# Start points of the state-space chunk pipeline relative to the paired projection stream

A Trainium2 kernel in Tile, reviewed for correctness before it was run.

## The reference

~~~python
import math
import jax, jax.numpy as jnp
from jax import lax
import numpy as np
D_MODEL = 1024
BATCH = 1
SEQ = 1024
DEPTH = 1
ATT_HEADS = 16
ATT_KV_HEADS = 2
ATT_HEAD_DIM = 64
ATT_WIDTH = ATT_HEADS * ATT_HEAD_DIM
KV_WIDTH = ATT_KV_HEADS * ATT_HEAD_DIM
WINDOW = 128
ATT_BLOCK = 128
REL_BUCKETS = 32
REL_MAX_DIST = 128
SG_GROUPS = 8
SG_CHUNK = 128
SG_WIDTH = 1024
SG_GROUP_DIM = SG_WIDTH // SG_GROUPS
SSM_WIDTH = 2 * D_MODEL
SSM_HEAD_DIM = 64
SSM_HEADS = SSM_WIDTH // SSM_HEAD_DIM
SSM_GROUPS = 4
SSM_STATE = 128
SSM_CONV = 4
SSM_CHUNK = 128
SSM_CONV_DIM = SSM_WIDTH + 2 * SSM_GROUPS * SSM_STATE
N_BRANCHES = 3
IN_SIZES = (ATT_WIDTH, KV_WIDTH, KV_WIDTH, ATT_WIDTH,
            SG_WIDTH, SG_WIDTH, SG_WIDTH,
            SSM_WIDTH, SSM_CONV_DIM, SSM_HEADS,
            N_BRANCHES * D_MODEL)
IN_COLS = sum(IN_SIZES)
EPS = 1e-6
kernel_name = "hybrid_swa_sgu_ssd_gated_merge"
def _split_points():
    return [int(v) for v in np.cumsum(np.array(IN_SIZES))[:-1]]
def rms_norm(x, g):
    xf = x.astype(jnp.float32)
    y = xf * lax.rsqrt(jnp.mean(xf * xf, axis=-1, keepdims=True) + EPS)
    return (y * g.astype(jnp.float32)).astype(x.dtype)
def t5_causal_bucket(dist):
    max_exact = REL_BUCKETS // 2
    dist_f = jnp.maximum(dist, 1).astype(jnp.float32)
    large = max_exact + (jnp.log(dist_f / max_exact) / math.log(REL_MAX_DIST / max_exact)
                         * (REL_BUCKETS - max_exact)).astype(jnp.int32)
    large = jnp.minimum(large, REL_BUCKETS - 1)
    return jnp.where(dist < max_exact, dist, large)
def sliding_window_attention(q, k, v, sinks, rel_bias):
    bsz, seq = q.shape[:2]
    nb = seq // ATT_BLOCK
    grp = ATT_HEADS // ATT_KV_HEADS
    qb = q.reshape(bsz, nb, ATT_BLOCK, ATT_KV_HEADS, grp, ATT_HEAD_DIM) * (ATT_HEAD_DIM ** -0.5)
    def band(t):
        tb = t.reshape(bsz, nb, ATT_BLOCK, ATT_KV_HEADS, ATT_HEAD_DIM)
        prev = jnp.pad(tb, ((0, 0), (1, 0), (0, 0), (0, 0), (0, 0)))[:, :-1]
        return jnp.concatenate([prev, tb], axis=2)
    kk, vv = band(k), band(v)
    logits = jnp.einsum('bnqkgd,bnskd->bnkgqs', qb, kk).astype(jnp.float32)
    qi = jnp.arange(ATT_BLOCK, dtype=jnp.int32)[:, None]
    kj = jnp.arange(2 * ATT_BLOCK, dtype=jnp.int32)[None, :]
    dist = qi + ATT_BLOCK - kj
    in_window = (dist >= 0) & (dist < WINDOW)
    key_exists = (jnp.arange(nb)[:, None] > 0) | (kj >= ATT_BLOCK)
    mask = in_window[None] & key_exists[:, None, :]
    bias = rel_bias.astype(jnp.float32)[t5_causal_bucket(jnp.maximum(dist, 0))]
    bias = jnp.transpose(bias, (2, 0, 1)).reshape(ATT_KV_HEADS, grp, ATT_BLOCK, 2 * ATT_BLOCK)
    logits = jnp.where(mask[None, :, None, None], logits + bias[None, None], -jnp.inf)
    sink = sinks.astype(jnp.float32).reshape(ATT_KV_HEADS, grp)[None, None, :, :, None, None]
    m = jnp.maximum(jnp.max(logits, axis=-1, keepdims=True), sink)
    p = jnp.exp(logits - m)
    p = p / (jnp.sum(p, axis=-1, keepdims=True) + jnp.exp(sink - m))
    out = jnp.einsum('bnkgqs,bnskd->bnqkgd', p.astype(vv.dtype), vv)
    return out.reshape(bsz, seq, ATT_WIDTH)
def chunked_spatial_gate(u, v, ln_g, ln_b, w_s, b_s):
    bsz, seq = u.shape[:2]
    nc = seq // SG_CHUNK
    vf = v.astype(jnp.float32)
    mu = jnp.mean(vf, axis=-1, keepdims=True)
    var = jnp.mean(jnp.square(vf - mu), axis=-1, keepdims=True)
    vn = ((vf - mu) * lax.rsqrt(var + EPS) * ln_g.astype(jnp.float32) + ln_b.astype(jnp.float32)).astype(v.dtype)
    vc = vn.reshape(bsz, nc, SG_CHUNK, SG_GROUPS, SG_GROUP_DIM)
    causal = jnp.tril(jnp.ones((SG_CHUNK, SG_CHUNK), dtype=bool))
    w = jnp.where(causal[None], w_s, jnp.zeros_like(w_s))
    mixed = jnp.einsum('gts,bcsgd->bctgd', w, vc) + jnp.transpose(b_s)[None, None, :, :, None]
    return u * mixed.reshape(bsz, seq, SG_WIDTH)
def causal_depthwise_conv(x, w, b):
    ch = x.shape[-1]
    y = lax.conv_general_dilated(x, w[:, None, :].astype(x.dtype), window_strides=(1,),
                                 padding=[(SSM_CONV - 1, 0)],
                                 dimension_numbers=('NWC', 'WIO', 'NWC'),
                                 feature_group_count=ch)
    return y + b
def ssd_mixer(z, xbc, dt_raw, conv_w, conv_b, dt_bias, a_log, d_skip, norm_g):
    bsz, seq = z.shape[:2]
    nc = seq // SSM_CHUNK
    hpg = SSM_HEADS // SSM_GROUPS
    L = SSM_CHUNK
    xbc = jax.nn.silu(causal_depthwise_conv(xbc, conv_w, conv_b))
    gn = SSM_GROUPS * SSM_STATE
    xs = xbc[..., :SSM_WIDTH]
    b_in = xbc[..., SSM_WIDTH:SSM_WIDTH + gn]
    c_in = xbc[..., SSM_WIDTH + gn:]
    dt = jax.nn.softplus(dt_raw.astype(jnp.float32) + dt_bias.astype(jnp.float32))
    a = -jnp.exp(a_log.astype(jnp.float32))
    x_heads = xs.astype(jnp.float32).reshape(bsz, seq, SSM_HEADS, SSM_HEAD_DIM)
    xdt = (x_heads * dt[..., None]).reshape(bsz, nc, L, SSM_GROUPS, hpg, SSM_HEAD_DIM)
    bc = b_in.astype(jnp.float32).reshape(bsz, nc, L, SSM_GROUPS, SSM_STATE)
    cc = c_in.astype(jnp.float32).reshape(bsz, nc, L, SSM_GROUPS, SSM_STATE)
    a_dt = (dt * a).reshape(bsz, nc, L, SSM_GROUPS, hpg).transpose(0, 3, 4, 1, 2)
    a_cs = jnp.cumsum(a_dt, axis=-1)
    causal = jnp.tril(jnp.ones((L, L), dtype=bool))
    seg = a_cs[..., :, None] - a_cs[..., None, :]
    decay_in = jnp.exp(jnp.where(causal, seg, -jnp.inf))
    cb = jnp.einsum('bclgn,bcsgn->bcgls', cc, bc)
    y_diag = jnp.einsum('bcgls,bgjcls,bcsgjp->bclgjp', cb, decay_in, xdt)
    decay_to_end = jnp.exp(a_cs[..., -1:] - a_cs)
    states = jnp.einsum('bcsgn,bgjcs,bcsgjp->bcgjpn', bc, decay_to_end, xdt)
    chunk_decay = jnp.exp(a_cs[..., -1])
    def carry_state(h, inp):
        dec, st = inp
        return h * dec[..., None, None] + st, h
    init = jnp.zeros((bsz, SSM_GROUPS, hpg, SSM_HEAD_DIM, SSM_STATE), jnp.float32)
    _, prev = lax.scan(carry_state, init, (jnp.moveaxis(chunk_decay, -1, 0), jnp.moveaxis(states, 1, 0)))
    prev = jnp.moveaxis(prev, 0, 1)
    y_off = jnp.einsum('bclgn,bcgjpn,bgjcl->bclgjp', cc, prev, jnp.exp(a_cs))
    y = (y_diag + y_off).reshape(bsz, seq, SSM_HEADS, SSM_HEAD_DIM) + d_skip.astype(jnp.float32)[:, None] * x_heads
    y = y.reshape(bsz, seq, SSM_WIDTH) * jax.nn.silu(z.astype(jnp.float32))
    yg = y.reshape(bsz, seq, SSM_GROUPS, SSM_WIDTH // SSM_GROUPS)
    yg = yg * lax.rsqrt(jnp.mean(yg * yg, axis=-1, keepdims=True) + EPS)
    y = yg.reshape(bsz, seq, SSM_WIDTH) * norm_g.astype(jnp.float32)
    return y.astype(z.dtype)
def hybrid_layer(x, w_in, g_pre, g_post, rel_bias, sinks, sg_ln_g, sg_ln_b, sg_w, sg_b,
                 conv_w, conv_b, dt_bias, a_log, d_skip, ssm_norm_g,
                 w_br_att, w_br_sg, w_br_ssm, w_out):
    bsz, seq = x.shape[:2]
    h = rms_norm(x, g_pre)
    proj = jnp.einsum('bsd,dc->bsc', h, w_in)
    (q, k, v, z_a, u, v_s, z_s, z_m, xbc, dt_raw, gate_logits) = jnp.split(proj, _split_points(), axis=-1)
    q = q.reshape(bsz, seq, ATT_HEADS, ATT_HEAD_DIM)
    k = k.reshape(bsz, seq, ATT_KV_HEADS, ATT_HEAD_DIM)
    v = v.reshape(bsz, seq, ATT_KV_HEADS, ATT_HEAD_DIM)
    y_att = sliding_window_attention(q, k, v, sinks, rel_bias) * jax.nn.silu(z_a)
    y_sg = chunked_spatial_gate(u, v_s, sg_ln_g, sg_ln_b, sg_w, sg_b) * jax.nn.silu(z_s)
    y_ssm = ssd_mixer(z_m, xbc, dt_raw, conv_w, conv_b, dt_bias, a_log, d_skip, ssm_norm_g)
    gates = jax.nn.sigmoid(gate_logits.reshape(bsz, seq, N_BRANCHES, D_MODEL))
    merged = (gates[:, :, 0] * (y_att @ w_br_att)
              + gates[:, :, 1] * (y_sg @ w_br_sg)
              + gates[:, :, 2] * (y_ssm @ w_br_ssm))
    out = merged @ w_out
    return x + rms_norm(out, g_post)
def setup_inputs(seed: int = 0) -> dict:
    key = jax.random.key(seed)
    ks = jax.random.split(key, 24)
    f32 = jnp.float32
    nrm = lambda k, shape, s: (jax.random.normal(k, shape, f32) * s)
    dt0 = jnp.exp(jax.random.uniform(ks[12], (DEPTH, SSM_HEADS), f32, math.log(1e-3), math.log(1e-1)))
    return {
        "x": nrm(ks[0], (BATCH, SEQ, D_MODEL), 1.0),
        "w_in": nrm(ks[1], (DEPTH, D_MODEL, IN_COLS), D_MODEL ** -0.5),
        "norm_pre": 1.0 + nrm(ks[2], (DEPTH, D_MODEL), 0.02),
        "norm_post": 1.0 + nrm(ks[3], (DEPTH, D_MODEL), 0.02),
        "rel_bias": nrm(ks[4], (REL_BUCKETS, ATT_HEADS), 0.5),
        "att_sinks": nrm(ks[5], (DEPTH, ATT_HEADS), 0.5),
        "sg_ln_g": 1.0 + nrm(ks[6], (DEPTH, SG_WIDTH), 0.02),
        "sg_ln_b": nrm(ks[7], (DEPTH, SG_WIDTH), 0.02),
        "sg_w": nrm(ks[8], (DEPTH, SG_GROUPS, SG_CHUNK, SG_CHUNK), SG_CHUNK ** -0.5),
        "sg_b": 1.0 + nrm(ks[9], (DEPTH, SG_GROUPS, SG_CHUNK), 0.02),
        "ssm_conv_w": nrm(ks[10], (DEPTH, SSM_CONV, SSM_CONV_DIM), SSM_CONV ** -0.5),
        "ssm_conv_b": nrm(ks[11], (DEPTH, SSM_CONV_DIM), 0.02),
        "ssm_dt_bias": dt0 + jnp.log(-jnp.expm1(-dt0)),
        "ssm_a_log": jnp.log(jax.random.uniform(ks[13], (DEPTH, SSM_HEADS), f32, 1.0, 16.0)),
        "ssm_d": 1.0 + nrm(ks[14], (DEPTH, SSM_HEADS), 0.02),
        "ssm_norm_g": 1.0 + nrm(ks[15], (DEPTH, SSM_WIDTH), 0.02),
        "w_br_att": nrm(ks[16], (DEPTH, ATT_WIDTH, D_MODEL), ATT_WIDTH ** -0.5),
        "w_br_sg": nrm(ks[17], (DEPTH, SG_WIDTH, D_MODEL), SG_WIDTH ** -0.5),
        "w_br_ssm": nrm(ks[18], (DEPTH, SSM_WIDTH, D_MODEL), SSM_WIDTH ** -0.5),
        "w_out": nrm(ks[19], (DEPTH, D_MODEL, D_MODEL), D_MODEL ** -0.5),
    }
def reference(x, w_in, norm_pre, norm_post, rel_bias, att_sinks, sg_ln_g, sg_ln_b, sg_w, sg_b,
              ssm_conv_w, ssm_conv_b, ssm_dt_bias, ssm_a_log, ssm_d, ssm_norm_g,
              w_br_att, w_br_sg, w_br_ssm, w_out):
    for layer in range(DEPTH):
        x = hybrid_layer(x, w_in[layer], norm_pre[layer], norm_post[layer], rel_bias,
                         att_sinks[layer], sg_ln_g[layer], sg_ln_b[layer], sg_w[layer], sg_b[layer],
                         ssm_conv_w[layer], ssm_conv_b[layer], ssm_dt_bias[layer], ssm_a_log[layer],
                         ssm_d[layer], ssm_norm_g[layer],
                         w_br_att[layer], w_br_sg[layer], w_br_ssm[layer], w_out[layer])
    return x
_first_inputs = setup_inputs
def setup_inputs(seed=0):
    import zlib
    import numpy as np
    out = dict(_first_inputs(seed))
    spreads = {}
    factors = {}
    for name, (base, spread) in spreads.items():
        noise = np.random.default_rng([zlib.crc32(name.encode()), seed]).standard_normal(out[name].shape)
        drawn = base * np.exp(spread * noise) if base else spread * noise
        out[name] = __import__('jax').numpy.asarray(drawn.astype(out[name].dtype))
    for name, factor in factors.items():
        out[name] = (out[name] * factor).astype(out[name].dtype)
    return out
_narrow_inputs = setup_inputs
def setup_inputs(seed=0):
    out = dict(_narrow_inputs(seed))
    wider = {'norm_post': 4.78,
     'att_sinks': 12.0,
     'sg_ln_g': 12.0,
     'sg_ln_b': 12.0,
     'sg_b': 9.56,
     'ssm_conv_b': 4.03,
     'ssm_d': 9.44,
     'ssm_norm_g': 5.35}
    for name, times in wider.items():
        mean = out[name].mean()
        out[name] = (mean + times * (out[name] - mean)).astype(out[name].dtype)
    return out
_drawn_inputs = setup_inputs
def setup_inputs(seed=0):
    import zlib
    import numpy as np
    out = dict(_drawn_inputs(seed))
    spreads = {}
    factors = {'att_sinks': 9.983, 'rel_bias': 3.633}
    for name, (base, spread) in spreads.items():
        noise = np.random.default_rng([zlib.crc32(name.encode()), seed]).standard_normal(out[name].shape)
        drawn = base * np.exp(spread * noise) if base else spread * noise
        out[name] = __import__('jax').numpy.asarray(drawn.astype(out[name].dtype))
    for name, factor in factors.items():
        out[name] = (out[name] * factor).astype(out[name].dtype)
    return out
~~~

## The kernel before

This version produced NaN or inf:

~~~text
NonfiniteError: x_dr_94 has 16384 nan elements, 25%
~~~

Parts that the change does not touch are left out, as marked.

~~~python
import math
from contextlib import ExitStack
import numpy as np
import concourse.bass as bass
import concourse.tile as tile
from concourse import mybir
from concourse.masks import make_identity
from concourse._compat import with_exitstack
F32 = mybir.dt.float32
F32R = mybir.dt.float32r
AF = mybir.ActivationFunctionType
ALU = mybir.AluOpType
AX = mybir.AxisListType
PSUM = bass.MemoryType.PSUM
DRAM = bass.MemoryType.DRAM
P = 128
S = 1024
D = 1024
NB = S // P
KT = D // P
EPS = 1e-6
NEG = -1e30
NGATE = 2
NPY = 2
OFF = {}
# ... lines 26 to 32 left out
def hybrid_kernel(ctx, tc, t, out):
    nc = tc.nc
    V, A, G, T = nc.vector, nc.scalar, nc.gpsimd, nc.tensor
    ctx.enter_context(tc.manual_schedule(engines={mybir.EngineType.PE}))
    const = ctx.enter_context(tc.tile_pool(name="const", bufs=1))
    dram = ctx.enter_context(tc.tile_pool(name="dram", bufs=1, space=DRAM))
    wp = ctx.enter_context(tc.tile_pool(name="wp", bufs=1))
    ps_mm = ctx.enter_context(tc.tile_pool(name="ps_mm", bufs=3, space=PSUM))
    ps_tr = ctx.enter_context(tc.tile_pool(name="ps_tr", bufs=2, space=PSUM))
    ac_open = ExitStack()
    ps_ac = ac_open.enter_context(tc.tile_pool(name="ps_ac", bufs=3, space=PSUM))
    def psum(pool, tag):
        return pool.tile([P, 512], F32, name="ps_" + tag, tag=tag)
    ident = const.tile([P, P], F32, name="ident")
    make_identity(nc, ident)
    mhalf_row = const.tile([P, 64], F32, name="mhalf_row")
# ... lines 49 to 53 left out
    bst = const.tile([P, NB, 4, 8], F32, name="bst")
    ssum = const.tile([P, 32], F32, name="ssum")
    acs, etot, dth, edec = (const.tile([P, NB, 32], F32, name=nm) for nm in ("acs", "etot", "dth", "edec"))
    y_dr = dram.tile([32, P, S], F32, name="y_dr")
    gate_dr = dram.tile([24, P, S], F32, name="gate_dr")
    acs_dr = dram.tile([2 * P, P], F32, name="acs_dr")
    v_dr = dram.tile([P, NB, P], F32, name="v_dr")
    vs_dr = dram.tile([P, NB, D], F32, name="vs_dr")
    rs_dr = dram.tile([32, P], F32, name="rs_dr")
    x_dr, z_dr = (dram.tile([4, NB, P, 4, P], F32, name=nm) for nm in ("x_dr", "z_dr"))
    bc_dr = dram.tile([4, NB, P, 2, P], F32, name="bc_dr")
    uz_dr = dram.tile([8, P, S], F32, name="uz_dr")
# ... lines 66 to 70 left out
    def load_w(src, pool=wp, bufs=3, eng=V):
        n = src.shape[-1]
        raw = pool.tile([P, n], F32, name="raw", tag="raw", bufs=bufs)
        nc.sync.dma_start(out=raw, in_=src)
        hi = pool.tile([P, n], F32R, name="whi", tag="whi", bufs=bufs)
        lo = pool.tile([P, n], F32R, name="wlo", tag="wlo", bufs=bufs)
# ... lines 77 to 97 left out
    def tc_unit(srcs, lhs, evac, n, mid=None, lead=False):
        def run(ws):
# ... lines 100 to 104 left out
            for tt, k0, k1 in plan:
# ... lines 106 to 108 left out
                for kt in range(k0, k1):
                    if mid is not None and kt == KT // 2:
                        mid(tt)
                    whi, wlo = ws[kt // per]
# ... lines 113 to 120 left out
    class Stream:
# ... lines 122 to 128 left out
        def _step(self):
            while True:
                if self.cur is None:
# ... lines 132 to 135 left out
                    self.cur, self.loaded = self.loaded, None
                if self.loaded is None and self.units:
                    self.loaded = self._load()
                c = next(self.cur, None)
# ... lines 140 to 155 left out
    class PairStream:
        AHEAD = 4
# ... lines 158 to 165 left out
        def _load(self, u, k):
            if u < len(self.units) and (u, k) not in self.raw:
                r = wp.tile([P, 1024], F32, name="raw", tag="raw", bufs=3)
# ... lines 169 to 172 left out
        def _sum(self, u, out, x, y, op):
# ... lines 174 to 178 left out
            else:
                b[out] = self.pool.tile([P, 512], F32, name="ts", bufs=2)
# ... lines 181 to 186 left out
        def _prepare(self, q):
            u, i = divmod(q, 7)
            self._second()
            if i == 0:
# ... lines 191 to 193 left out
                self._sum(u, "T2", "T3", "B11", ALU.add)
            elif i == 1:
                self._sum(u, "T1", "B12", "B11", ALU.subtract)
                self._load(u + 1, 0)
            elif i == 3:
                self._load(u + 1, 1)
            elif i == 4:
                self._sum(u, "T4", "T2", "B21", ALU.subtract)
            elif i == 6:
                self._sum(u + 1, "T3", "B22", "B12", ALU.subtract)
            src = self.b[u][("B11", "T2", "T1", "T3", "B22", "T4", "B21")[i]]
            if q % 2 == 0:
                self.slot = [wp.tile([P, 1024], F32R, name=n, tag=n, bufs=3) for n in ("whi", "wlo")]
# ... lines 207 to 212 left out
        def _work(self):
            self.waiting, self.fresh = self.waiting + self.fresh, []
            for _ in range(2 if len(self.waiting) > 3 else 1):
                while self.waiting and len(self.active) < 2 and (len(self.begun) < 2 or self.begun[-2] not in self.active):
                    self.active.append(self.waiting.pop(0))
                    self.begun.append(self.active[-1])
# ... lines 219 to 221 left out
        def _step(self):
# ... lines 223 to 231 left out
            hi, lo = self.ops.pop(self.done)
            o = psum(ps_ax, "ax") if self.done % 4 == 3 else psum(ps_mm, "mm")
            self.done += 1
            if i == 0:
# ... lines 236 to 243 left out
            def tmp(name):
                t[name] = self.pool.tile([P, 516], F32, name="tp", bufs=8)
# ... lines 246 to 253 left out
            elif i == 1:
                t["u2"] = self.pool.tile([P, 512], F32, name="tu", bufs=1)
                V.tensor_tensor(t["u2"], t["s1"][:, 4:], o, op=ALU.add)
            elif i == 2:
                V.tensor_tensor(tmp("u4"), t["u2"], o, op=ALU.add)
            elif i == 3:
                V.tensor_tensor(tmp("c22"), t["u4"][:, 4:], o, op=ALU.add)
                V.tensor_tensor(tmp("u3"), t["u2"], o, op=ALU.add)
                self.units[u][1](22, t["c22"])
            elif i == 4:
                block(12, "u4")
            elif i == 5:
                block(21, "u3", ALU.subtract)
            else:
                block(11, "s1")
            return 2.8
# ... lines 270 to 273 left out
    edge = ph1.enter_context(tc.tile_pool(name="edge", bufs=1, side="right"))
    wcv = edge.tile([P, 120], F32, name="wcv")[:, 0:96].rearrange("p (t k) -> p t k", k=4)
    hp = ph1.enter_context(tc.tile_pool(name="hp", bufs=1, side="right"))
    hB = {(i, j): [hp.tile([P, 4, 512], F32R, name=f"h{i}{j}{part}") for part in range(2)]
# ... lines 278 to 282 left out
    vsp = tc.tile_pool(name="vsp", bufs=1)
    vsp_open = ExitStack()
    vsp = vsp_open.enter_context(vsp)
    def gate_unit(i):
        def evac(half, ps):
            for f in range(2):
                gt = vsp.tile([P, 256], F32, name="vst", bufs=3)
# ... lines 290 to 293 left out
    def vs_unit(qd):
        def evac(tt, o):
            vt = vsp.tile([P, 256], F32, name="vst", bufs=3)
# ... lines 297 to 303 left out
    if True:
        with tc.tile_pool(name="xp", bufs=1) as xp:
            gpre = xp.tile([P, D], F32, name="gpre")
            dtr = xp.tile([P, NB, 32], F32, name="dtr")
            dtb = xp.tile([P, 32], F32, name="dtb")
            alog = xp.tile([P, 32], F32, name="alog")
            def load_x(tt):
                xt = xp.tile([P, D], F32, name="xt", bufs=2)
                for i in range(1 if tt else 2):
                    f = slice(i * 512, (i + 1) * 512) if tt == 0 else slice(0, D)
                    nc.sync.dma_start(out=xt[:, f], in_=t["x"][tt * P:(tt + 1) * P, f])
                return xt
            def norm(tt, xt):
                sq = xp.tile([P, D], mybir.dt.bfloat16, name="sq", bufs=1)
                ss = xp.tile([P, 2], F32, name="ss", bufs=2)
# ... lines 319 to 321 left out
                rs = xp.tile([P, 1], F32, name="rs", bufs=2)
                V.tensor_tensor(rs, ss[:, 0:1], ss[:, 1:2], op=ALU.add)
                rsqrt(rs, rs, 1.0 / D)
                hh = xp.tile([P, D], F32, name="hh", bufs=3)
# ... lines 326 to 343 left out
            def first_w(i):
                wfirst.append(load_w(t["w_first"][i], xp, 4, G if i % 2 else V))
            with tc.manual_schedule(engines={mybir.EngineType.DVE, mybir.EngineType.Activation}):
                hh[0] = norm(0, xts.pop(0))
# ... lines 348 to 359 left out
            def first_evac(tt, o):
                vt = xp.tile([P, 384], F32, name="vt", bufs=3)
# ... lines 362 to 379 left out
            ones = xp.tile([P, P], F32, name="ones")
            V.memset(ones, 1.0)
            tri = xp.tile([P, P], F32, name="tri")
# ... lines 383 to 385 left out
            lowr = xp.tile([P, P], F32, name="lowr")
# ... lines 387 to 390 left out
            ab = xp.tile([P, n], F32, name="ab")
            V.scalar_tensor_tensor(ab, dtf, -1.0, dtf, op0=ALU.mult, op1=ALU.max)
            e = xp.tile([P, n], F32, name="e")
# ... lines 394 to 397 left out
            s2 = xp.tile([P, n], F32, name="s2")
# ... lines 399 to 406 left out
            aneg = xp.tile([P, 32], F32, name="aneg")
            A.activation(aneg, alog, AF.Exp)
            adt = xp.tile([P, NB, 32], F32, name="adt")
# ... lines 410 to 423 left out
            for i in range(2):
                ps = psum(ps_tr, "tr")
                T.transpose(ps[:, :P], flat(acs)[:, i * P:(i + 1) * P], ident)
                at = xp.tile([P, P], F32, name="at", bufs=2)
                A.copy(at, ps[:, :P])
                nc.sync.dma_start(out=acs_dr[i * P:(i + 1) * P, :], in_=at)
    with ExitStack() as es:
        ac = es.enter_context(tc.tile_pool(name="ac", bufs=1, reuse_waits="tile"))
        kk = [[ac.tile([P, S], F32R, name=f"k{i}{j}") for j in range(2)] for i in range(2)]
# ... lines 433 to 443 left out
        def q_unit(pr):
            def evac(half, ps):
                if half == 0:
                    qs[pr] = [ac.tile([P, S], F32R, name=f"q{i}", bufs=2) for i in range(2)]
# ... lines 448 to 456 left out
        def za_unit(pr):
            def evac(half, ps):
                if half == 0:
                    za[pr] = ac.tile([P, S], F32, name="za", bufs=2)
# ... lines 461 to 465 left out
        bias = ac.tile([P, 16, P], F32, name="bias")
        nc.sync.dma_start(out=bias, in_=t["rel"])
        sink = ac.tile([P, 128], F32, name="sink")[:, 0:16]
        bcast_load(sink, t["sinks"])
        own = ac.tile([P, 2, P], F32, name="own")
# ... lines 471 to 473 left out
        va = ac.tile([P, NB, P], F32, name="va", tag="yst", bufs=2)
        nc.sync.dma_start(out=va, in_=v_dr)
        vhl = [ac.tile([P, NB, P], F32R, name=f"v{i}") for i in range(2)]
# ... lines 477 to 482 left out
        def att_scores(n):
            pr, b0 = n // 4, (n % 4) * 2
            khi, klo = kk[pr // 4]
            s = ac.tile([P, 2, 2, P + 1], F32, name="s", bufs=3)
# ... lines 487 to 489 left out
            for i in range(2):
                pl = psum(ps_ac, "ac").rearrange("p (b k) -> p b k", b=2)
                for bb in range(2):
                    b = b0 + bb
                    k0 = max(b - 1, 0) * P
                    o = pl[:, bb, P:] if b == 0 else pl[:, bb, :]
                    lq = qs[pr][i][:, b * P:(b + 1) * P]
                    T.matmul(o, lhsT=lq, rhs=khi[:, k0:(b + 1) * P], start=True, stop=False)
                    T.matmul(o, lhsT=lq, rhs=klo[:, k0:(b + 1) * P], start=False, stop=True)
                if b0 == 0:
                    G.memset(s[:, 0, i, 0:P], NEG)
                    A.copy(s[:, 1, i, 0:P], pl[:, 1, 0:P])
                else:
                    A.copy(s[:, :, i, 0:P], pl[:, :, 0:P])
                V.copy_predicated(s[:, :, i, 0:P], own.bitcast(mybir.dt.uint32), pl[:, :, P:])
# ... lines 505 to 507 left out
            mx = ac.tile([P, 4], F32, name="mx", bufs=3)
            V.tensor_reduce(mx, s4, axis=AX.X, op=ALU.max, negate=True)
            p = ac.tile([P, 4, P + 1], F32, name="p", bufs=3)
            den = ac.tile([P, 4], F32, name="den", bufs=3)
# ... lines 512 to 516 left out
        def att_transpose(n):
# ... lines 518 to 522 left out
            full = [ac.tile([P, 4, P], F32R, name=f"pt{i}", bufs=2) for i in range(2)]
# ... lines 524 to 526 left out
            for i in range(2):
                cur = ac.tile([P, 4, P], F32R, name=f"pc{i}", bufs=1)
                prv = ac.tile([P, 4, P], F32R, name=f"pp{i}", bufs=1)
# ... lines 530 to 536 left out
        def att_values(n):
# ... lines 538 to 550 left out
            lo = ac.tile([64, 512], F32, name="lo", bufs=1)
            A.copy(lo, po[64:P, :])
            if n % 4 == 0:
                yst[pr] = ac.tile([P, S], F32, name="yst", bufs=2)
# ... lines 555 to 562 left out
        for n in range(32 + 3):
            if n < 32:
                att_scores(n)
                if n % 4 == 0:
                    if n // 4 + 1 < 8:
                        st.add(q_unit(n // 4 + 1), za_unit(n // 4 + 1))
                    else:
                        st.add(*[vs_unit(qd) for qd in range(2, 4)], *[gate_unit(i) for i in range(NGATE)])
            st.fill(2.6)
# ... lines 572 to 579 left out
    sop = es7.enter_context(tc.tile_pool(name="sop", bufs=1, side="right", reuse_waits="tile"))
    s2, s1, s4 = ([sop.tile([P, 4, 512], F32R, name=f"S{i}{part}") for part in range(2)] for i in (2, 1, 4))
# ... lines 582 to 586 left out
    with tc.tile_pool(name="bp", bufs=1, reuse_waits="tile") as bp:
        made = []
        for kt in range(5):
            if kt < 4:
                r = {}
                for ij, h in hB.items():
                    r[ij] = bp.tile([P, 512], F32, name="r%d%d" % ij)
                    V.tensor_tensor(r[ij], h[0][:, kt, :].bitcast(F32), h[1][:, kt, :].bitcast(F32), op=ALU.add)
                x1, x2, x4 = (bp.tile([P, 512], F32, name=f"x{i}", bufs=2) for i in (1, 2, 4))
                x3 = bp.tile([P, 512], F32, name="x3", bufs=4)
# ... lines 597 to 610 left out
    ep = es7.enter_context(tc.tile_pool(name="ep", bufs=1, side="right", reuse_waits="tile"))
    ap_open = ExitStack()
    ap = ap_open.enter_context(tc.tile_pool(name="ap", bufs=1, side="right", reuse_waits="tile"))
    ac_open.close()
    ps_ac = ctx.enter_context(tc.tile_pool(name="ps_a2", bufs=2, space=PSUM))
    ps_ax = ctx.enter_context(tc.tile_pool(name="ps_ax", bufs=1, space=PSUM))
# ... lines 617 to 630 left out
    def z_pair(g, n):
        def silu(b, d):
            th = ap.tile([P, 512], F32, name="acc", bufs=2)
# ... lines 634 to 640 left out
    def zu_pair(g):
        us = {}
        def silu(half, d, u):
            th = ap.tile([P, 512], F32, name="acc", bufs=2)
            A.activation(th, d, AF.Tanh, scale=0.5)
            yield 1
            V.scalar_tensor_tensor(d, th, 1.0, d, op0=ALU.add, op1=ALU.mult)
            yield 1
            V.scalar_tensor_tensor(d, u, 0.5, d, op0=ALU.mult, op1=ALU.mult)
            nc.sync.dma_start(out=uz_dr[g, :, half * 512:(half + 1) * 512], in_=d)
        def evac(b, d):
            half, d = b // 10 - 1, d[:, 4:]
            if b in (12, 22):
                us[half] = d
            else:
                pst.fresh.append(silu(half, d, us.pop(half)))
        return [t["w_zu"][g][k] for k in range(2)], evac
    def conv_pair(g, n):
        held = {}
        def conv(half, k, d):
            ti = g * 4 + 2 * n + k if n < 2 else 16 + 4 * k + g
            body = d[:, 4:]
            acc = ap.tile([P, 512], F32, name="acc", bufs=2)
            A.activation(acc, body, AF.Identity, scale=wcv[:, ti, 3:4], bias=bcv[:, ti:ti + 1])
            yield 1
            for tap in range(3):
                V.scalar_tensor_tensor(acc, d[:, 1 + tap:513 + tap], wcv[:, ti, tap:tap + 1], acc,
                                       op0=ALU.mult, op1=ALU.add)
                if tap == 1:
                    yield 1
            yield 1
            A.activation(body, acc, AF.Tanh, scale=0.5)
            yield 1
            V.scalar_tensor_tensor(body, body, 1.0, acc, op0=ALU.add, op1=ALU.mult)
            if n < 2:
                store(x_dr, g, half, 2 * n + k, body)
            else:
                store(bc_dr, g, half, k, body)
        def evac(b, d):
            half, k = b // 10 - 1, b % 10 - 1
            if half == 1:
                held[k] = d
                return
            V.memset(d[:, 1:4], 0.0)
            d1 = held.pop(k)
            V.tensor_copy(d1[:, 1:4], d[:, 513:516])
            pst.fresh += [conv(0, k, d), conv(1, k, d1)]
        return [t["w_xbc"][3 * g + n][k] for k in range(2)], evac
    def hb(x, c, g):
        return x[:, c, g * 8:(g + 1) * 8].unsqueeze(2).broadcast_to([P, 8, 64])
    v8 = lambda x: x.rearrange("p (h d) -> p h d", h=8)
    v4 = lambda x: x.rearrange("p (j l) -> p j l", j=4)
    gates = iter(range((24 - NGATE) // 2))
    zu = iter(range(8))
    for g, kinds in enumerate(("xzxzxg", "xzxzxgg", "xzxzxgg", "xzxzxgg", "uuuuuuuugggg")):
        cv, z = iter((2, 0, 1)), iter(range(2))
        for kind in kinds:
            pst.add(conv_pair(g, next(cv)) if kind == "x" else z_pair(g, next(z)) if kind == "z"
                    else zu_pair(next(zu)) if kind == "u" else gate_pair(next(gates)))
    with tc.tile_pool(name="mp", bufs=1, reuse_waits="tile") as mp, tc.manual_schedule(
            engines={mybir.EngineType.DVE, mybir.EngineType.Activation, mybir.EngineType.Pool, mybir.EngineType.SP}):
        gmask = mp.tile([P, P], F32, name="gmask")
        V.memset(gmask, 0.25)
        G.affine_select(gmask, gmask, pattern=[[1, P]], compare_op=ALU.is_ge, fill=0.0, base=0,
                        channel_multiplier=-1)
        state = mp.tile([P, 512], F32, name="st")
        xs, bcs, zz, segs, eas = {}, {}, {}, {}, {}
        def load_x(n):
            xs[n] = mp.tile([P, 4, P], F32, name="xch")
            nc.sync.dma_start(out=xs[n], in_=x_dr[n // 8, n % 8])
            bcs[n] = mp.tile([P, 2, P], F32, name="bcch", bufs=2)
            nc.sync.dma_start(out=bcs[n], in_=bc_dr[n // 8, n % 8])
        def load_z(n):
            zz[n] = mp.tile([P, 4, P], F32, name="zch")
            nc.sync.dma_start(out=zz[n], in_=z_dr[n // 8, n % 8])
        def rows(n):
            g, c = divmod(n, 8)
            return acs_dr[c * 32 + g * 8:c * 32 + g * 8 + 8, :]
        def load_a(n, i):
            seg = mp.tile([P, 4, P], F32, name="seg", bufs=3)
            src = rows(n)[i * 4:(i + 1) * 4].rearrange("h l -> (h l)").unsqueeze(0).broadcast_to([P, 4 * P])
            nc.sync.dma_start(out=seg.rearrange("p h l -> p (h l)"), in_=src)
            segs[n, i] = seg
        def load_e(n):
            eas[n] = mp.tile([P, 4, P], F32, name="ea")
            for i in range(2):
                src = rows(n).rearrange("(j i) l -> i j l", i=2)[i].unsqueeze(0).broadcast_to([64, 4, P])
                nc.sync.dma_start(out=eas[n][i * 64:(i + 1) * 64], in_=src)
        def relu(n, i):
            g, c = divmod(n, 8)
            seg = segs[n, i]
            for j in range(4):
                A.activation(seg[:, j, :], seg[:, j, :], AF.Relu, scale=-1.0,
                             bias=acs[:, c, g * 8 + i * 4 + j:g * 8 + i * 4 + j + 1])
        def chunk(n):
            g, c = divmod(n, 8)
            def local(i):
                V.tensor_tensor(segs[n, i], segs[n, i], gt.unsqueeze(1).broadcast_to([P, 4, P]), op=ALU.mult)
            x, bc = xs.pop(n), bcs.pop(n)
            bT, cT = bc[:, 0, :], bc[:, 1, :]
            pg = psum(ps_tr, "tr")
            T.matmul(pg[:, 0:P], lhsT=bT, rhs=cT, start=True, stop=True)
            T.transpose(pg[:, P:2 * P], bT, ident)
            px = psum(ps_tr, "tr")
            for j in range(4):
                T.transpose(px[:, j * P:(j + 1) * P], x[:, j, :], ident)
            gt = mp.tile([P, P], F32, name="gtm")
            V.tensor_tensor(gt, pg[:, 0:P], gmask, op=ALU.mult)
            b = mp.tile([P, P], F32, name="btok")
            V.tensor_copy(b, pg[:, P:2 * P])
            xd = mp.tile([P, 512], F32, name="xdt")
            V.tensor_tensor(v8(xd), v8(px), hb(dth, c, g), op=ALU.mult)
            y = mp.tile([P, 4, P], F32, name="y", bufs=2)
            for j in range(4):
                A.activation(y[:, j, :], x[:, j, :], AF.Copy, scale=dsk[:, g * 4 + j:g * 4 + j + 1])
            A.activation(segs[n, 0], segs[n, 0], AF.Exp, scale=-1.0)
            if c + 1 < NB:
                load_a(n + 1, 0)
            yield
            if c + 1 < NB:
                load_x(n + 1)
                xe = mp.tile([P, 512], F32, name="xde")
                G.tensor_tensor(v8(xe), v8(xd), hb(edec, c, g), op=ALU.mult)
            local(0)
            relu(n, 1)
            yield
            A.activation(segs[n, 1], segs[n, 1], AF.Exp, scale=-1.0)
            if c > 0:
                A.activation(eas[n], eas[n], AF.Exp)
            yield
            if c == 0:
                load_z(n)
            local(1)
            if g < 3:
                yield
            if c > 0:
                po = psum(ps_ac, "ac")
                for j in range(4):
                    js = slice(j * P, (j + 1) * P)
                    T.matmul(po[:, js], lhsT=state[:, js], rhs=cT, start=True, stop=True)
                t1 = eas.pop(n)
                V.scalar_tensor_tensor(t1, v4(po), 0.5, t1, op0=ALU.mult, op1=ALU.mult)
            if c + 1 < NB:
                pn = psum(ps_ac, "ac")
                T.matmul(pn, lhsT=b, rhs=xe, start=True, stop=True)
                if c == 0:
                    A.copy(state, pn)
                else:
                    G.tensor_tensor(v8(state), v8(state), hb(etot, c, g), op=ALU.mult)
            yield
            pd = psum(ps_ac, "ac")
            for h in range(8):
                r = slice((h % 2) * 64, (h % 2) * 64 + 64)
                T.matmul(pd[r, (h // 2) * P:(h // 2 + 1) * P], lhsT=xd[:, h * 64:(h + 1) * 64],
                         rhs=segs[n, h // 4][:, h % 4, :], start=True, stop=True)
            if 0 < c < NB - 1:
                V.tensor_tensor(state, state, pn, op=ALU.add)
            V.tensor_tensor(y, y, v4(pd), op=ALU.add)
            if c > 0:
                G.tensor_tensor(y, y, t1, op=ALU.add)
            if c + 1 < NB:
                load_a(n + 1, 1)
                relu(n + 1, 0)
            yield
            if c + 1 < NB:
                load_e(n + 1)
            sq = zz.pop(n)
            G.tensor_tensor(y, y, sq, op=ALU.mult)
            yield
            yield
            A.activation(sq, y, AF.Square)
            for j in range(4):
                A.activation(y[:, j, :], y[:, j, :], AF.Copy, scale=ng[:, g * 4 + j:g * 4 + j + 1])
            yield
            ss = mp.tile([P, P], F32, name="ssy")
            G.tensor_tensor(sq[:, 0:2, :], sq[:, 0:2, :], sq[:, 2:4, :], op=ALU.add)
            G.tensor_tensor(ss, sq[:, 0, :], sq[:, 1, :], op=ALU.add)
            if c + 1 < NB:
                load_z(n + 1)
            yield
            nc.sync.dma_start(out=y_dr[g * 4:(g + 1) * 4, :, c * P:(c + 1) * P].rearrange("j p s -> p j s"), in_=y)
            yield
            yield
            pn = psum(ps_tr, "tr")
            T.matmul(pn[:, 0:1], lhsT=ss, rhs=one, start=True, stop=True)
            A.copy(ssum[:, n:n + 1], pn[:, 0:1])
        begin = {}
        for g in range(4):
            for c in range(NB):
                begin[46 + 49 * g + (6 if g < 3 else 5) * c] = g * 8 + c
        running = []
        while running or begin:
            w, r = divmod(pst.done, 49)
            if w < 4 and r == 42:
                load_x(w * 8)
                load_a(w * 8, 0)
            elif w < 4 and r == 44:
                relu(w * 8, 0)
            elif w < 4 and r == 45:
                load_a(w * 8, 1)
            if pst.done in begin:
                running.append(chunk(begin.pop(pst.done)))
            running = [job for job in running if next(job, running) is not running]
            pst.run(1)
        V.tensor_scalar(ssum, ssum, 1.0 / 2048.0, EPS, op0=ALU.mult, op1=ALU.add)
        G.tensor_tensor(ssum, ssum, mhalf.broadcast_to([P, 32]), op=ALU.pow)
        rt = mp.tile([32, P], F32, name="gtm")
        ps = psum(ps_tr, "tr")
        T.transpose(ps[0:32, 0:P], ssum, ident)
        A.copy(rt, ps[0:32, 0:P])
        nc.sync.dma_start(out=rs_dr, in_=rt)
    with ExitStack() as es:
        gp = es.enter_context(tc.tile_pool(name="gp", bufs=1, reuse_waits="tile"))
        lng = gp.tile([P, 8], F32, name="lng")
        lnb = gp.tile([P, 8], F32, name="lnb")
        mv = gp.tile([P, NB, 2], F32, name="mv")
        rsv = gp.tile([P, NB], F32, name="rsv")
        ones = gp.tile([P, P], F32, name="ones")
        V.memset(ones, 1.0)
        nc.sync.dma_start(out=lng, in_=t["ln_g"])
        nc.sync.dma_start(out=lnb, in_=t["ln_b"])
        for c in range(NB):
            V.bn_aggr(mv[:, c, :], bst[:, c, :, 0:6])
        V.tensor_scalar(rsv, mv[:, :, 1], EPS, None, op0=ALU.add)
        G.tensor_tensor(rsv, rsv, mhalf.broadcast_to([P, NB]), op=ALU.pow)
        sg = {}
        def sg_load(g):
            gs = slice(g * P, (g + 1) * P)
            vg = gp.tile([P, NB, P], F32, name="vg", bufs=2)
            nc.sync.dma_start(out=vg, in_=vs_dr[:, :, gs])
            w = gp.tile([P, P], F32, name="sgw", bufs=2)
            nc.sync.dma_start(out=w, in_=t["sg_wT"][:, g, :])
            bb = gp.tile([P, P], F32, name="sgb", bufs=2)
            bcast_load(bb, t["sg_b"][gs])
            G.affine_select(w, w, pattern=[[1, P]], compare_op=ALU.is_ge, fill=0.0, base=0, channel_multiplier=-1)
            G.tensor_tensor(vg, vg, mv[:, :, 0:1].broadcast_to([P, NB, P]), op=ALU.subtract)
            V.tensor_tensor(vg, vg, rsv.unsqueeze(2).broadcast_to([P, NB, P]), op=ALU.mult)
            uz = gp.tile([P, S], F32, name="uz", bufs=2)
            nc.sync.dma_start(out=uz, in_=uz_dr[g])
            sg[g] = vg, w, bb, uz
        def sg_mix(g):
            vg, w, bb, uz = sg.pop(g)
            pw = psum(ps_tr, "tr")
            T.matmul(pw[:, 0:P], lhsT=ones, rhs=w, start=True, stop=True)
            V.scalar_tensor_tensor(bb, pw[:, 0:P], lnb[:, g:g + 1], bb, op0=ALU.mult, op1=ALU.add)
            for half in range(2):
                pm = psum(ps_ac, "ac")
                for j in range(4):
                    T.matmul(pm[:, j * P:(j + 1) * P], lhsT=vg[:, half * 4 + j, :], rhs=w, start=True, stop=True)
                yt = gp.tile([P, 4, P], F32, name="yts", bufs=2)
                V.scalar_tensor_tensor(yt, pm.rearrange("p (j s) -> p j s", j=4), lng[:, g:g + 1],
                                       bb.unsqueeze(1).broadcast_to([P, 4, P]), op0=ALU.mult, op1=ALU.add)
                ytf = yt.rearrange("p j s -> p (j s)")
                V.tensor_tensor(ytf, ytf, uz[:, half * 512:(half + 1) * 512], op=ALU.mult)
                nc.sync.dma_start(out=y_dr[24 + g, :, half * 512:(half + 1) * 512], in_=ytf)
        left = 7 * len(pst.units) - 4 - pst.done
        sg_load(0)
        pst.run(2)
        left -= 2
        for g in range(8):
            pst.run((left * (g + 1)) // 8 - (left * g) // 8)
            if g < 7:
                sg_load(g + 1)
            sg_mix(g)
    ap_open.close()
    py = ctx.enter_context(tc.tile_pool(name="py", bufs=1, reuse_waits="tile"))
    spare = {}
    def slot(n):
        if n in spare:
            return spare.pop(n)
        k = n % 12
        return [(py if k < NPY else pz).tile([P, S], F32R, name=f"y{i}", tag=f"y{i}_{k}") for i in range(2)]
    rsb = {}
    def load_y(n, eng=V):
        raw = (py if n % 4 < 2 else pz).tile([P, S], F32, name=f"yraw{n % 4 // 2}", bufs=2)
        nc.sync.dma_start(out=raw, in_=y_dr[n])
        if n < 16:
            if n % 4 == 0:
                rsb[0] = py.tile([P, S], F32, name="rsb", bufs=1)
                bcast_load(rsb[0], rs_dr[n // 4 * 8:n // 4 * 8 + 8, :].rearrange("c l -> (c l)"))
            G.tensor_tensor(raw, raw, rsb[0], op=ALU.mult)
        hi, lo = slot(n)
        A.copy(hi, raw)
        eng.tensor_tensor(lo, raw, hi.bitcast(F32), op=ALU.subtract)
        return hi, lo
    ys, pools, merged = {}, [], []
    def br_unit(un, dd):
        gi = (2, 2, 0, 1)[un]
        gt = {}
        def rhs(part, kt, half):
            return ys[un * 8 + kt][part][:, half * 512:(half + 1) * 512]
        def evac(half, ps):
            if half == 0:
                gt[0] = pools[0].tile([P, S], F32, name="gld", bufs=2)
                nc.sync.dma_start(out=gt[0], in_=gate_dr[gi * 8 + dd])
            fs = slice(half * 512, (half + 1) * 512)
            m = merged[dd][:, fs]
            if un == 0:
                V.scalar_tensor_tensor(m, gt[0][:, fs], 1.0, ps, op0=ALU.add, op1=ALU.mult)
            else:
                tm = pools[0].tile([P, 512], F32, name="tm", bufs=2)
                V.scalar_tensor_tensor(tm, gt[0][:, fs], 1.0, ps, op0=ALU.add, op1=ALU.mult)
                V.tensor_tensor(m, m, tm, op=ALU.add)
        return ct_unit(t["w_br"][un * 8 + dd], rhs, evac, (2, 4, 5, 6, 7, KT) if un == dd == 0 else (KT,))
    br = [br_unit(un, dd) for un in range(4) for dd in range(8)]
    for n in range(NPY):
        ys[n] = load_y(n)
    st.add(*br[:8])
    st.loaded = st._load()
    pst.run(4)
    es7.close()
    ph1.close()
    pz = ctx.enter_context(tc.tile_pool(name="pz", bufs=1, reuse_waits="tile"))
    pools.append(pz)
    for n in range(NPY, 12):
        spare[n] = slot(n)
    merged.extend(pz.tile([P, S], F32, name=f"mg{i}") for i in range(8))
    for n in range(NPY, 8):
        ys[n] = load_y(n)
    for un in range(4):
        st.fill(5.2 * 8)
        if un < 3:
            for n in range(un * 8 + 8, un * 8 + 16):
                ys[n] = load_y(n)
            st.add(*br[un * 8 + 8:un * 8 + 16])
            st.fill(5.2 * 8)
    st.drain()
    ms = []
    for kt in range(KT):
        hi, lo = slot(32 + kt)
        A.activation(hi, merged[kt], AF.Copy, scale=0.5)
        V.scalar_tensor_tensor(lo, merged[kt], 0.5, hi.bitcast(F32), op0=ALU.mult, op1=ALU.subtract)
        ms.append((hi, lo))
    def m_tc(part, kt, tt):
        return ms[kt][part][:, tt * P:(tt + 1) * P]
    gpost = pz.tile([P, D], F32, name="gpost", tag="gld", bufs=2)
    bcast_load(gpost, t["g_post"])
    ssq = pz.tile([P, NB, 4], F32, name="ssq")
    def o_unit(qd):
        def evac(tt, o):
            cs = slice(qd * 256, (qd + 1) * 256)
            sq = pz.tile([P, 256], F32, name="sqo", bufs=1)
            A.activation(sq, o, AF.Square, accum_out=ssq[:, tt, qd:qd + 1])
            V.tensor_tensor(merged[tt][:, cs], o, gpost[:, cs], op=ALU.mult)
            if qd < 3:
                return
            xt = py.tile([P, D], F32, name="xt2", tag="yraw0", bufs=2)
            nc.sync.dma_start(out=xt, in_=t["x"][tt * P:(tt + 1) * P, :])
            rs = pz.tile([P, 1], F32, name="rso", bufs=2)
            V.tensor_reduce(rs, ssq[:, tt, :], axis=AX.X, op=ALU.add)
            rsqrt(rs, rs, 1.0 / D)
            for i in range(2 if tt == NB - 1 else 1):
                f = slice(i * 512, (i + 1) * 512) if tt == NB - 1 else slice(0, D)
                V.scalar_tensor_tensor(merged[tt][:, f], merged[tt][:, f], rs, xt[:, f],
                                       op0=ALU.mult, op1=ALU.add)
                nc.sync.dma_start(out=out[tt * P:(tt + 1) * P, f], in_=merged[tt][:, f])
        return tc_unit([t["w_out"][qd][i] for i in range(2)], m_tc, evac, 256, lead=qd == 0)
    st.add(*[o_unit(qd) for qd in range(4)])
    st.drain()
def _buckets():
    dist = (np.arange(P)[:, None] - np.arange(P)[None, :]) % P
    large = 16 + (np.log(np.maximum(dist, 1) / 16.0) / math.log(8.0) * 16.0).astype(np.int64)
    return np.where(dist < 16, dist, np.minimum(large, 31))
def _layout(inp):
    a = {k: np.asarray(v) for k, v in inp.items()}
    w = a["w_in"][0]
    def cols(c0, n):
        return w[:, c0:c0 + n]
    def ct(m, tiles):
        return m.reshape(KT, P, tiles, P).transpose(2, 1, 0, 3).reshape(tiles, P, KT * P)
    def tcl(m, n):
        q = m.shape[1] // n
        return m.reshape(2, 4, P, q, n).transpose(3, 0, 2, 1, 4).reshape(q, 2, P, 4 * n)
    o = {}
    o["x"] = a["x"][0]
    first = np.concatenate([cols(OFF["vs"], 256), cols(OFF["v"], 128), cols(OFF["dt"], 32)], 1)
    o["w_first"] = first.reshape(4, 2, P, 416).transpose(0, 2, 1, 3).reshape(4, P, 832)
    o["w_vs"] = tcl(cols(OFF["vs"], 1024), 256)[1:]
    o["w_out"] = tcl(a["w_out"][0], 256)
    o["w_gate"] = ct(cols(OFF["gate"], P * NGATE), NGATE)
    def pairs(m, n):
        return m.reshape(2, 4, P, n, 2, P).transpose(3, 0, 2, 4, 1, 5).reshape(n, 2, P, 1024)
    o["w_gp"] = pairs(cols(OFF["gate"] + P * NGATE, 3072 - P * NGATE), (24 - NGATE) // 2)
    o["w_zm"] = pairs(cols(OFF["zm"], 2048), 8)
# ... lines 1025 to 1050 left out
def kernel(**inputs):
# ... lines 1052 to 1056 left out
    for name, a in arrs.items():
        arrays[f"in_{name}_dram"] = a
        t[name] = nc.dram_tensor(f"in_{name}_dram", a.shape, mybir.dt.from_np(a.dtype), kind="ExternalInput").ap()
    out = nc.dram_tensor("out_0_dram", (S, D), F32, kind="ExternalOutput").ap()
# ... lines 1061 to 1065 left out
~~~

## The change

The chunked state-space mixer runs interleaved with the seven-product projection stream `pst`. Its chunks and their prefetches start when `pst.done` reaches given counts. The edit moves the first chunk of each group, its `load_x`/`load_a` prefetch, its `relu` and its second `load_a` two products later. The convolved inputs that the deferred jobs store to `x_dr` are then in DRAM before the first chunk load is issued.

~~~diff
--- before.py
+++ after.py
@@ -826,18 +826,18 @@
             A.copy(ssum[:, n:n + 1], pn[:, 0:1])
         begin = {}
         for g in range(4):
             for c in range(NB):
-                begin[46 + 49 * g + (6 if g < 3 else 5) * c] = g * 8 + c
+                begin[48 + 49 * g + (6 if g < 3 else 5) * c] = g * 8 + c
         running = []
         while running or begin:
             w, r = divmod(pst.done, 49)
-            if w < 4 and r == 42:
+            if w < 4 and r == 44:
                 load_x(w * 8)
                 load_a(w * 8, 0)
-            elif w < 4 and r == 44:
+            elif w < 4 and r == 46:
                 relu(w * 8, 0)
-            elif w < 4 and r == 45:
+            elif w < 4 and r == 47:
                 load_a(w * 8, 1)
             if pst.done in begin:
                 running.append(chunk(begin.pop(pst.done)))
             running = [job for job in running if next(job, running) is not running]
~~~

## The check

The check is the build for the chip, then a run in the instruction-level simulator with its race detector on. The run must end, and the outputs must be finite and agree with the reference within bounds. The ways it can end:

A. it passes
B. a data race: two accesses to the same memory (SBUF, PSUM or DRAM) that nothing orders, a PSUM bank conflict among them
C. a semaphore race: a wait that different increments can meet, or an increment or clear that is not ordered with a wait and can change what the wait sees
D. deadlock or hang: instructions wait on each other for ever, whether the build finds the cycle, the simulator stops, or the run times out
E. NaN or inf turns up in an output or on the way
F. wrong values: finite, but they differ from the reference by more than the check allows
G. a read of memory that was never written or still holds another tile's data, or an access out of bounds
H. the build refuses the kernel: no space, an operand or instruction that the hardware rules do not allow, or a check of the builder such as low-precision accumulation
I. the chip stops the program with an error

## The review, before the run

**Riskiest place: `load_x(w * 8)` at `r == 44` for `w == 0`.** It reads `x_dr[0, 0]`, 128·4·128 = 65536 elements. The old failure, 16384 NaN (25%), is one of the four `j` planes, so one convolution job had not issued its store when the load was issued.

Group 0 is "xzxzxg", six units of seven products. The last "x" unit (`n = 1`) covers products 28–34. Its `evac` queues `conv(0,1)`, `conv(1,1)` at product 32 and `conv(0,0)`, `conv(1,0)` at product 34.

A conv generator has four yields, so it takes five calls, and `store` is in the fifth. `_work` keeps at most two jobs active. It makes one round per step, or two if `len(self.waiting) > 3`. The visible tail of `_step` ends in `return 2.8` with no `_work` after the evacuations, so a new job gets its first call in the next step.

Trace, taking z jobs as two calls (their body is not shown):
- The first four conv jobs run in steps 5–9 and 10–14. Step 14 has four jobs waiting and makes two rounds. The z jobs end at step 17.
- The second x unit runs in steps 19–23 and 24–28. Its z jobs end at step 31.
- The last x unit's first pair runs in steps 33–37, and its second pair in steps 38–42.

The missing `j = 2` plane is therefore stored inside step 42. The old load, issued before step 42, misses exactly this plane and finds `j = 3`, which matches the reported 25%. The new load is issued before step 44, one full step after the store.

If z jobs take three calls, the backlog moves the last pair to steps 39–42. The store is then in step 42, still before the load. Gate jobs, if any, queue behind these and cannot delay them. The margin is thin but positive in both cases.

**Other groups.** For `w = 1, 2, 3` the loads come at 93, 142 and 191. The last x units end at 77, 126 and 175, a gap of 16 products. `bc_dr` comes from the first x unit. `z_dr` is loaded from the fourth chunk step, long after its jobs. These are safe.

**Trigger arithmetic.** `r` values 44, 46, 47 and 48 all lie below 49. `begin` keys 48+49g stay in the same `w`, and no key collides. Group 3 ends with a chunk at 230, twelve calls, so the loop exits at `done = 242`.

**Slots.** Loads, `relu` and chunks all move by two, so chunk-to-chunk distances are unchanged.
- `seg` (3 buffers): `load_a(8,1)` at 96 reuses `(7,0)`, last read by the `pd` matmuls at 95.
- `xch`: `load_x(8)` at 93 follows chunk 7's reads at 90.
- `y` (2 buffers): in group 3 the store is call 10 and reuse comes at call 11.
- `ssy`, `gtm`, `btok`, `xdt`, `zch`, `ea`: the last use is issued before the next first write.

**PSUM.** `ps_tr` and `ps_ac` are used by the chunk and `ps_mm`/`ps_ax` by the stream, so the shift adds no sharing. Pools take 3+2+2+1 = 8 banks, the number the Trainium skill's "PSUM — Partial Sum Buffer" page gives. `po`, `pn`, `pd` rotate through two slots, with `po` consumed by `t1` before `pd`.

**Order between engines.** DVE, Activation, Pool, SP and PE follow program order here. Chunk and stream share no on-chip tile tag, so the shift adds no slot cycle. The DRAM store-to-load dependency is tracked once the store comes first.

**Tail.** `left` = 273−4−242 = 27, then 25 after `pst.run(2)`; 269 products are done before the final `pst.run(4)`. `uz_dr[7]` is queued by product 244 and loaded near 265. Safe.

**Numerics, shapes, dtypes:** untouched. No arithmetic changes.

Least trust: the one- or two-step margin at `done = 44`, because parts of `_step` and the z jobs are hidden.

A 0.84, B 0.02, C 0.01, D 0.03, E 0.05, F 0.03, G 0.01, H 0.01, I 0.00

Forecast: A

## The result

The version produced NaN or inf.

~~~text
NonfiniteError: gate_dr_89 has 65536 nan elements, 50%
~~~

## The repair

A later version passed the same check. Against the failing version:

~~~diff
--- before.py
+++ after.py
@@ -942,18 +942,20 @@
                 V.scalar_tensor_tensor(tm, gt[0][:, fs], 1.0, ps, op0=ALU.add, op1=ALU.mult)
                 V.tensor_tensor(m, m, tm, op=ALU.add)
         return ct_unit(t["w_br"][un * 8 + dd], rhs, evac, (2, 4, 5, 6, 7, KT) if un == dd == 0 else (KT,))
     br = [br_unit(un, dd) for un in range(4) for dd in range(8)]
     for n in range(NPY):
         ys[n] = load_y(n)
     st.add(*br[:8])
     st.loaded = st._load()
     pst.run(4)
+    while pst.fresh or pst.waiting or pst.active:
+        pst._work()
     es7.close()
     ph1.close()
     pz = ctx.enter_context(tc.tile_pool(name="pz", bufs=1, reuse_waits="tile"))
     pools.append(pz)
     for n in range(NPY, 12):
         spare[n] = slot(n)
     merged.extend(pz.tile([P, S], F32, name=f"mg{i}") for i in range(8))
     for n in range(NPY, 8):
         ys[n] = load_y(n)
~~~

## Why

**Which data is missing.** `gate_dr` is `[24, P, S]`. The message counts 65536 NaN elements as 50%, so the access covers 131072 = 128·1024 elements. That is one `gate_dr[gi * 8 + dd]`, as loaded in `br_unit`. Half of it, one 128×512 block, was never written.

**Why it was never written.** The pair stream does part of its work in deferred jobs. In the printed pairs, `evac` puts a generator into `pst.fresh`, and the store sits inside the generator. `_work` moves `fresh` to `waiting`, then to `active`, and advances the jobs. The last branch of `_step` is `block(11, "s1")`, followed by `return 2.8`. A job queued there needs a later `_work` call.

For the last product there is none. The group strings give 6 + 7 + 7 + 7 + 12 = 39 units, so 273 products. The main loop and the gated branch bring `pst.done` to 269 = 38·7 + 3. Then `pst.run(4)` performs products 269 to 272, which are `i` = 3 to 6 of the last unit. It evacuates blocks 22, 12, 21 and 11. The next lines are `es7.close()` and `ph1.close()`, and nothing touches `pst` again. If `gate_pair` defers its store as the printed pairs do, which the repair bears out, the job of block 11 gets no call, and its store is not in the program at all.

**Which gate tile it is.** The last unit is a gate pair, number 10 of `range((24 - NGATE) // 2)`. By the `w_gp` layout it holds gate tiles 2 + 2·10 = 22 and 23. The body of `gate_pair` is left out. If it numbers blocks as `conv_pair` does (`half, k = b // 10 - 1, b % 10 - 1`), block 11 is the first half of tile 22. `un = 0` uses `gi = 2`, so `dd = 6` loads tile 22 and finds exactly one half missing. Block 21, the other half of that tile, must then have been stored in the last step. That fits a short job, but the job's length is not shown.

**What the edit had to do with it.** The edit did not create this fault. `left = 7 * len(pst.units) - 4 - pst.done` adapts to the two-product shift, so the older version also ended with `pst.run(4)` and no further `_work`. Its run stopped earlier, at `x_dr`. After the edit the first report is a load that lies later in the code. The version that passed keeps the shifted counts, so the `x_dr` fault was repaired and this one came into view.

**The repair.** The two added lines are the whole repair:

`while pst.fresh or pst.waiting or pst.active:`
`    pst._work()`

They run every remaining job to its end. They stand after the last product is evacuated and before `es7.close()` ends pools opened on that stack. They also precede `pools.append(pz)`, without which no `br_unit` evacuation can take its `gld` tile. The store is therefore in the code before the load that needs it, and an ordinary tracked DRAM dependency orders the two. This is a cure: the missing values are written, and the check is not loosened. No line of the repair is unrelated.

**Not settled.** The runs do not show whether further jobs were unfinished, for instance for tile 23, because the tool stops at its first report.

## On a chip

Yes, by the code: the store is never emitted, so `br_unit` would read whatever `gate_dr` held in DRAM and multiply it into `merged`. `w_out` would then spread the error over whole output rows of one token half, and nothing in the printed code would raise an error. No chip run is shown.

## The review in hindsight

The review's conclusion on `x_dr` held: the run got past that load, and the later passing version keeps the moved start points.

It went wrong in the tail: "269 products are done before the final `pst.run(4)`. `uz_dr[7]` is queued by product 244 and loaded near 265. Safe." This counts products. It checks only `uz_dr`, and treats the stream as finished once its products are. `gate_dr`, which the last four units of "uuuuuuuugggg" write, was not followed to its load in `br_unit`.

The needed fact was already in the review: "a new job gets its first call in the next step." Applied to product 272 it gives a step that does not exist. The printed code shows `pst.run(4)` followed directly by `es7.close()`, and no later use of `pst`. By contrast, the other stream ends with `st.drain()`. Those lines raise the question without the hidden body of `gate_pair`.

The remark "Gate jobs, if any, queue behind these and cannot delay them" looked at gate jobs only as a possible delay for other jobs, not as jobs that must themselves finish. The review also named the `done = 44` margin as the place of least trust, so its doubt stayed at the edited lines. E received 0.05.

## What to carry to other kernels

When a software pipeline queues work as generators, count the calls after the last item as carefully as those before the first. A job that is queued in the last step and never advanced emits no instructions at all. Follow each part of a DRAM scratch tensor from its store to the loads that read it, and look for an explicit drain before those loads are issued and before the pools the jobs use close. When a change cures the first NaN report, the rest of the program has not been checked by the earlier run, so faults behind it may still stand.
